# A change to a kernel

A Trainium2 kernel in raw Bass. Each change is traced through the code before it is run; then its result is given, and at the end why.

## The inputs

From the reference program:

~~~python
D_MODEL = 1024
BATCH = 1
SEQ = 512
DEPTH = 1
GRID_W = 64
CTX_LEN = 256
N_MIX_GROUPS = 4
D_GROUP = D_MODEL // N_MIX_GROUPS
D_MIX = N_MIX_GROUPS * D_GROUP
A_HEADS = 4
A_QK = 32
A_V = D_GROUP // A_HEADS
Q_BLOCK = 128
ROPE_BASE = 10000.0
B_HEADS = 4
B_DIM = D_GROUP // B_HEADS
WIN_R = 8
WIN_C = 16
POOL_SIZES = (2, 4, 8, 16)
POOL_CH = D_GROUP // len(POOL_SIZES)
HY_CH = D_GROUP
HY_ORDER = 2
HY_SHORT = 3
HY_BANDS = 16
HY_EMB = 1 + 2 * HY_BANDS
HY_HIDDEN = 64
HY_SIN_FREQ = 1.0
HY_MIN_DECAY = math.log(1e-2) / 1.5
HY_MAX_DECAY = math.log(1e-2) / 0.3
D_IN = 2 * A_HEADS * 2 * A_QK + A_HEADS * A_V + 3 * B_HEADS * B_DIM + D_GROUP + (HY_ORDER + 1) * HY_CH
N_EXPERTS = 16
N_EXPERT_GROUPS = 4
TOPK_GROUPS = 1
TOP_K = 2
D_EXPERT = 512
EPS = 1e-6
F32 = jnp.float32
ATTN_HEADS = 8
KV_HEADS = 2
Q_PER_KV = ATTN_HEADS // KV_HEADS
HEAD_DIM = 64
D_ATTN = ATTN_HEADS * HEAD_DIM
D_KV = KV_HEADS * HEAD_DIM
WINDOW = 128
BLOCK = 128
NUM_BUCKETS = 32
D_SSM = 512
def setup_inputs(seed=0):
    out = dict(first_inputs(seed))
    for name, value in second_inputs(seed + 1).items():
        if name != "x":
            out[name + "_2"] = value
    return out
def setup_inputs(seed=0):
    import zlib
    import numpy as np
    out = dict(_drawn_inputs(seed))
    spreads = {}
    factors = {'a_lambda': 8.0,
     'b_rpb': 8.0,
     'norm_gain_2': 8.0,
     'b_gate_2': 8.0,
     'attn_sink_2': 8.0,
     'rel_bias_table_2': 3.624,
     'ssm_a_re_2': 64.0,
     'ssm_a_im_2': 47.6,
     'ssm_log_dt_2': 49.744,
     'ssm_b_re_2': 64.0,
     'ssm_b_im_2': 64.0,
     'ssm_c_re_2': 64.0,
     'ssm_c_im_2': 64.0,
     'b_glu_2': 39.57}
    for name, (base, spread) in spreads.items():
        noise = np.random.default_rng([zlib.crc32(name.encode()), seed]).standard_normal(out[name].shape)
        drawn = base * np.exp(spread * noise) if base else spread * noise
        out[name] = jnp.asarray(drawn.astype(out[name].dtype))
    for name, factor in factors.items():
        out[name] = (out[name] * factor).astype(out[name].dtype)
    return out
~~~

## The kernel

This version passes the check below. Parts that the changes do not touch are left out, as marked.

~~~python
from contextlib import ExitStack
import math
import numpy as np
import concourse.bass as bass
from concourse import mybir
F32 = mybir.dt.float32
F32R = mybir.dt.float32r
ALU = mybir.AluOpType
ACT = mybir.ActivationFunctionType
AX_X = mybir.AxisListType.X
P = 128
D = 1024
KD = D // P
T = 512
C = 256
TC = T + C
QT = T // P
KT = TC // P
EPS = 1e-6
SLAB = 4096
RING = 3
PSLOTS = 4
HEADS = 4
# ... lines 24 to 28 left out
GRID_W = 64
WIN_R, WIN_C = 8, 16
# ... lines 31 to 36 left out
EXPERTS, EGROUPS, PER_GROUP = 16, 4, 4
DE = 512
PICKS = 2
OVER_MAX = (PICKS * T - 1) // P
# ... lines 41 to 74 left out
CONV_AT = {1: 0, 3: 1, 6: 2, 9: 3, 11: 4, 15: 5}
def turns(a, n):
    if a != "b":
        yield from [("s", 0, c) for c in range(2 if a == "a" else 1)]
    for i in range(n + 1):
# ... lines 80 to 85 stand in the diff
            yield from [("s", i + 1, c) for c in range(2 if a == "a" else 1)]
        if a == "a" and i in CONV_AT:
            yield ("conv", CONV_AT[i])
        if behind:
            yield ("o", i - 1)
# ... lines 91 to 102 stand in the diff
        return ("a", "ot"), "act"
    if kind == "pm":
        return ("pm",), "act"
    if kind == "s_b":
        return ("b", "s", turn[1], 0), "act"
    if kind == "conv":
        key = SECOND_CONV[turn[1]]
# ... lines 110 to 142 left out
        for n, (key, engine) in enumerate(units):
# ... lines 144 to 167 left out
SSM_PARTS = {}
# ... lines 169 to 174 left out
N_GATE = 2 * KD
# ... lines 176 to 209 left out
def two_blocks(nc, xT_d, ctxT_d, slabs_d, vec_d, row_d, small_d, tab_d, bias_b_d, moe_d, g_bias_d, ssm_B_d,
# ... lines 211 to 213 left out
    with ExitStack() as ctx:
# ... lines 215 to 221 left out
        def sem(name):
            return ctx.enter_context(nc.semaphore(name))
        PS = ctx.enter_context(nc.psum_tensor("PS", [P, 2 * PSLOTS, 512], F32))
        xT = sb("xT", [P, KD, T])
        gsq, gain4, nst = sb("gsq", [P, KD]), sb("gain4", [P, KD]), sb("nst", [P, 2, QT])
        hT = sb("hT", [P, KD, TC])
        ring = sb("ring", [P, RING, SLAB])
# ... lines 229 to 245 left out
        mixT = hT[:, :, 0:T]
        hT_flat = hT[:].rearrange("p k t -> p (k t)")
        def region(start, shape):
            n = int(np.prod(shape))
            assert start + n <= arena.shape[1], (start, shape)
            names = "abcd"[:len(shape)]
            flat = arena[:, start:start + n]
            if len(shape) == 1:
                return flat
            return flat.rearrange(f"p ({' '.join(names)}) -> p {' '.join(names)}",
                                  **{c: s for c, s in zip(names, shape)})
        R_FWD, R_INV, R_KS, R_HY, R_QKV = 0, 4096, 8192, 12288, 12288 + 6160
# ... lines 258 to 288 left out
        bias_b = region(R_KS, [HEADS, BIAS_ROWS * GRID_W])
# ... lines 290 to 293 left out
        pool_inv = region(R_HY, [2, T])
        hy_B = rstd[:, 0:2 * HY].rearrange("p (a b) -> p a b", a=2)
        silu_c = region(R_TMP, [8, 32])
        q_hi_a = hT[:, 4:6, 0:T]
        q_lo_a = hT[:, 6:8, 0:T]
        k_hi_a = hT[:, 0:2].rearrange("p j (i c) -> p (j i) c", c=256)
        k_lo_a = hT[:, 2:4].rearrange("p j (i c) -> p (j i) c", c=256)
        by_256 = lambda x: x.rearrange("p j (i c) -> p (j i) c", c=256)
        ring_flat = ring[:].rearrange("p a b -> p (a b)")
        k_4 = ring_flat[:, 0:2 * HEADS * TC].rearrange("p (h t) -> p h t", t=TC)
        q_4 = ring_flat[:, 2 * SLAB:3 * SLAB].rearrange("p (h t) -> p h t", t=T)
        q_hi_b = hT[:, 4:6, 0:T].rearrange("p j (i c) -> p j i c", c=256)
        q_lo_b = hT[:, 4:8, T:TC].rearrange("p (j i) c -> p j i c", i=2)
        k_hi_b, k_lo_b = region(R_FWD, [2, TC]), region(R_FWD + 2 * TC, [2, TC])
        o_a = region(R_QKV + 1024, [QT, 256])
# ... lines 309 to 315 stand in the diff
        def wo_chunk_done(eng, n):
            if n % 2:
                filled(eng, ("wo", n // 2))
            else:
# ... lines 320 to 328 left out
        prep_CA = region(R_HY + 6 * (T + 2), [2, 2, GQ, (STEP + 1) * CH])
        prep_tmp = region(R_HY + 6 * (T + 2) + 2304, [(STEP + 1) * CH * GQ])
        def prep_at(q, name):
            lo, hi = SSM_PARTS[name]
            return prep_scr[P * q:P * q + P, lo:hi]
        gain_diag, shift_diag, shift_rows = region(4096, [KD, P]), region(5120, [KD, P]), region(6144, [D])
# ... lines 335 to 338 left out
        shift_hi_lo, root_hi_lo, eps_t = region(5120, [D]), region(22096, [T]), region(28095, [1])
        gsq_32, root_rows, eps_n = post[:, 0].rearrange("p (k c) -> p k c", k=KD), rstd[:, 0:T], stat[:, 0, 0:1]
        hot_tile, hot_slot = region(14848, [PICKS * QT, LIST]), region(15872, [PICKS * QT, P])
        h_rows = region(0, [QT, D])
        moe_y = region(0, [QT, D])
        moe_hi = region(8192, [QT, D])
        taken = region(12288, [D])
        taken_hi, taken_lo = (hT_flat[:, at_:at_ + KD * P].rearrange("p (k t) -> p k t", k=KD) for at_ in (4096, 5120))
        moe_gT_hi, moe_gT_lo = region(14336, [DE // P, P]), region(13312, [DE // P, P])
        moe_w_hi = [region(8192, [SLAB]), region(22720, [SLAB]), region(0, [SLAB])]
# ... lines 349 to 355 stand in the diff
        rk_at = region(17600, [3, PICKS, QT])
        rk_expert = region(17632, [LIST])
        rk_le = region(17664, [OVER_MAX, EXPERTS])
        rk_min = region(17800, [QT])
# ... lines 360 to 427 left out
        def rounded(x):
            return bass.AP(twin[x.tensor.name], x.offset, x.ap)
        def as_float(x):
            return rounded(x).bitcast(F32)
        def split_weights(n):
# ... lines 433 to 436 left out
            part, n = n // KD, n % KD
# ... lines 438 to 465 left out
        def V(name, lo=0, hi=None):
            a, b = VEC[name]
            return vec[:, a + lo:(b if hi is None else a + hi)]
# ... lines 469 to 471 left out
        s_filled = sem("s_filled")
        s_act_read = sem("s_act_read")
# ... lines 474 to 515 left out
        s_pool_d = sem("s_pool_d")
# ... lines 517 to 533 left out
        s_moe_lo = [sem(f"s_moe_lo{j}") for j in range(3)]
# ... lines 535 to 541 left out
        s_y_act = sem("s_y_act")
        s_rows = sem("s_rows")
# ... lines 544 to 547 left out
        s_gsq, s_diag = sem("s_gsq"), sem("s_diag")
        s_w_a_hi, s_w_a_lo, s_chunk_a = sem("s_w_a_hi"), sem("s_w_a_lo"), sem("s_chunk_a")
# ... lines 550 to 571 left out
        s_op_hi, s_op_lo = sem("s_op_hi"), sem("s_op_lo")
# ... lines 573 to 580 left out
        s_moe_w = [sem(f"s_moe_w{j}") for j in range(3)]
# ... lines 582 to 589 left out
        def bank(key, half):
            return PS[:, 2 * U.slot(key) + half, :]
# ... lines 592 to 598 left out
        def read(eng, key):
            eng.wait_ge(s_act_read if U.by[key] == "act" else s_dve_read, U.released[key])
        def filled(eng, key):
            eng.wait_ge(s_filled, U.full(key))
# ... lines 603 to 614 left out
        def _(sp):
# ... lines 616 to 623 left out
            def load(n):
# ... lines 625 to 630 left out
                sp.dma_start(ring[:, slot, cols], slabs_d[n, :, cols]).then_inc(s_slab[slot], 16)
# ... lines 632 to 638 left out
            def load_late(key):
                n = slab_at[key]
                sp.dma_start(ring[:, SLOT_OF[n], :], slabs_d[n]).then_inc(s_slab[SLOT_OF[n]], 16)
            load(0)
            sp.dma_start(arena[:, R_HY:R_HY + 1024], row_d[:, ROW["f_b3"][0]:]).then_inc(s_decay_in, 16)
# ... lines 644 to 649 left out
            sp.dma_start(hT[:, :, T:TC], ctxT_d).then_inc(s_x, 16)
# ... lines 651 to 667 left out
            def stack(to, of, parts):
                for h in range(2):
                    for c in range(2):
                        rows = slice(64 * h + 32 * c, 64 * h + 32 * c + 32)
                        for b in parts:
                            sp.dma_start(as_float(to[32 * b:32 * b + 32, 2 * h + c:2 * h + c + 5:4]),
                                         as_float(of[rows])).then_inc(s_stack, 16)
# ... lines 675 to 682 left out
            sp.dma_start(y_rows[P * EXPERTS:], tab_d["no_token"].broadcast_to([P * OVER_MAX, D])).then_inc(s_y_clear, 16)
# ... lines 684 to 691 left out
            def groups_of(s, b):
                return hT[CH * s:CH * s + CH, :, T + NCH * b:T + NCH * b + NCH]
            def store_y(q):
                read(sp, ("sy", q))
                for s in range(STEP):
                    for a in range(2):
                        sp.dma_start(y_scr.rearrange("(a b c) (s k) -> a s c b k", a=8, c=CH, k=NCH)[2 * q + a, s],
                                     hT[CH * s:CH * s + CH, 2 * q + a, T:TC].rearrange("p (b k) -> p b k", k=NCH)
                                     ).then_inc(s_yscr, 16)
            def reload_y(q):
                sp.wait_ge(s_yscr, 16 * STEP * 2 * (q + 1))
                sp.dma_start(y_back[q], y_scr[P * q:P * q + P].rearrange("p (a n) -> p a n", a=2)).then_inc(s_yback, 16)
            filled(sp, ("wo", 1))
# ... lines 705 to 710 stand in the diff
            sp.wait_ge(s_route, 1)
            tiles = sp.value_load(tiles_i[0:1, 0:1], min_val=0, max_val=OVER_MAX) + EXPERTS
            def expert_of(j):
                return sp.value_load(expert_i[0:1, bass.ds(j, 1)], min_val=0, max_val=EXPERTS - 1)
            def load_w1_w3(j):
                e = expert_of(j)
                sp.wait_ge(s_moe_lo[0], 2 * j)
                sp.dma_start(ring[:, 0], moe_d[bass.ds(3 * e, 1)].rearrange("a p c -> p (a c)")).then_inc(s_moe_w[0], 16)
                sp.wait_ge(s_moe_lo[1], 2 * j)
                sp.dma_start(ring[:, 1], moe_d[bass.ds(3 * e + 1, 1)].rearrange("a p c -> p (a c)")).then_inc(s_moe_w[1], 16)
            def load_w2(j):
                e = expert_of(j)
# ... lines 723 to 733 stand in the diff
            last = expert_of(tiles - 1)
            sp.wait_ge(s_moe_lo[0], 2 * tiles)
            sp.dma_start(ring[:, 0], moe_d[bass.ds(3 * last + 2, 1)].rearrange("a p c -> p (a c)")).then_inc(s_moe_w[0], 16)
            sp.wait_ge(s_moe_lo[1], 2 * tiles)
            load(N_BEFORE_MOE)
            sp.wait_ge(s_moe_lo[2], 2 * tiles - 2)
            load(N_BEFORE_MOE + 1)
            sp.wait_ge(s_moe_lo[2], 2 * tiles)
            load(N_BEFORE_MOE + 2)
            sp.wait_ge(s_moe_y, tiles)
# ... lines 744 to 802 left out
            for k in range(KD):
                sp.wait_ge(s_final, k + 1)
                sp.dma_start(out_d[:, k], hT[:, k, 0:T]).then_inc(s_out, 16)
            sp.wait_ge(s_out, 16 * KD)
        @block.gpsimd
        def _(pool):
# ... lines 809 to 827 left out
            for q in range(Q_SSM):
# ... lines 829 to 837 left out
                pool.dma_start(prep_at(q, "D"), prep_D.rearrange("p a b -> p (a b)")).then_inc(s_out_ed, 16)
            pool.wait_ge(s_qk_hi, 3)
            nc.gpsimd.tensor_tensor(rounded(q_lo_b), q_b.rearrange("p j (i c) -> p j i c", c=256), as_float(q_hi_b),
                                    ALU.subtract).then_inc(s_qk_lo, 1)
            pool.wait_ge(s_qk_hi, 4)
            nc.gpsimd.tensor_tensor(rounded(k_lo_b), k_b, as_float(k_hi_b), ALU.subtract).then_inc(s_qk_lo, 1)
# ... lines 844 to 846 left out
            W = T + 2 * POOL_PAD
            src, lo, hi = pool_u, 0, W
            for level, half in enumerate((1, 1, 2, 4)):
                dst = pool_s[:, level % 2]
                if level == 0:
                    a, b, lo, hi = src[:, :, lo:hi - 1], src[:, :, lo + 1:hi], lo + 1, hi
                else:
                    a, b, lo, hi = src[:, :, lo:hi - 2 * half], src[:, :, lo + 2 * half:hi], lo + half, hi - half
                nc.gpsimd.tensor_tensor(dst[:, :, lo:hi], a, b, ALU.add).then_inc(s_pool, 1)
# ... lines 856 to 865 left out
                nc.gpsimd.tensor_tensor(pool_d[rows, group, :], pool_d[rows, group, :],
                                        pool_u[rows, group, POOL_PAD:POOL_PAD + T], ALU.subtract).then_inc(s_pool_d, 1)
                pool.wait_ge(s_pool_d, level + 1)
                src = dst
            pool.wait_ge(s_route, 1)
            tiles = pool.value_load(tiles_i[0:1, 0:1], min_val=0, max_val=OVER_MAX) + EXPERTS
            def take(at_):
                pool.indirect_dma_start(out=taken, out_offset=None, in_=stream_rows,
                                        in_offset=bass.IndirectOffsetOnAxis(ap=at_, axis=0)).then_inc(s_taken, 16)
            pool.wait_ge(s_rows, 16 * QT)
            pool.wait_ge(s_list, 1)
            take(tokens_i[:, 0:1])
            with pool.Fori(0, tiles) as j:
                pool.wait_ge(s_taken_tr, j + 1)
                pool.wait_ge(s_taken, 16 * j + 16)
                nc.gpsimd.tensor_copy(tile_i, tokens_i[:, bass.ds(j + 1, 1)]).then_inc(s_tile_i, 1)
# ... lines 882 to 884 left out
            pool.wait_ge(s_rows, 16 * tiles + 16 * QT)
# ... lines 886 to 897 left out
            def load_rotations(q):
                pool.dma_start(ssm_E.rearrange("p a b c -> p (a b c)"), prep_at(q, "E")).then_inc(s_ed, 16)
                pool.dma_start(ssm_D.rearrange("p a b -> p (a b)"), prep_at(q, "D")).then_inc(s_ed, 16)
# ... lines 901 to 935 left out
        def _(act):
# ... lines 937 to 943 left out
            nc.scalar.activation(silu_c[:, :, 0], V("c"), ACT.Silu).then_inc(s_silu, 1)
            nc.scalar.activation(silu_c[:, :, 1], V("c_ctx"), ACT.Silu).then_inc(s_silu, 1)
            def ada_copy(j):
# ... lines 947 to 949 left out
                nc.scalar.activation(ada_row, bank(("ada", j), 0), ACT.Copy).then_inc(s_act_read, 1)
# ... lines 951 to 964 left out
            def spectrum(f):
                filled(act, ("spec", f))
                nc.scalar.activation(spec[:, f].rearrange("p a b -> p (a b)"), both(("spec", f)),
                                     ACT.Copy).then_inc(s_act_read, 1)
# ... lines 969 to 971 left out
            for k in range(KD):
# ... lines 973 to 975 left out
                nc.scalar.activation(sq[:, k, T:TC], hT[:, k, T:TC], ACT.Square).then_inc(s_sq, 1)
# ... lines 977 to 987 left out
            def copy_unit(key, dst, src, scale=1.0):
                filled(act, key)
                nc.scalar.activation(dst, src, ACT.Copy, scale=scale).then_inc(s_act_read, 1)
# ... lines 991 to 993 left out
            nc.scalar.activation(ssm_p[:, 9], V("log_dt"), ACT.Exp).then_inc(s_ssm_e, 1)
            act.wait_ge(s_ssm_a, 1)
            nc.scalar.activation(ssm_p[:, 9], ssm_p[:, 0], ACT.Exp).then_inc(s_ssm_e, 1)
            nc.scalar.activation(ssm_p[:, 10], ssm_p[:, 0], ACT.Exp, scale=float(STEP)).then_inc(s_ssm_e, 1)
# ... lines 998 to 1022 left out
            for c in range(6):
                nc.scalar.activation(hy_u[:, c], hy_raw[:, c, 1:T + 1], ACT.Identity, bias=V("short_b", c, c + 1),
                                     scale=V("short_w", 6 + c, 7 + c)).then_inc(s_conv0, 1)
# ... lines 1026 to 1030 left out
            nc.scalar.activation(rounded(q_hi_a), q_a, ACT.Copy).then_inc(s_qk_hi, 1)
            act.wait_ge(s_conv, 6)
            copy_unit(("u_tr", 0), hy_tm.rearrange("p a b -> p (a b)"), both(("u_tr", 0)))
            nc.scalar.activation(rounded(k_hi_a), by_256(k_a), ACT.Copy).then_inc(s_qk_hi, 1)
            act.wait_ge(s_lam, 1)
            nc.scalar.activation(lam[:, 2:4], lam[:, 0:2], ACT.Exp).then_inc(s_lam_e, 1)
            def out_tr(a, qt):
                key = (a, "ot", qt)
                filled(act, key)
                first = 0 if a == "a" else 2
                nc.scalar.activation(mixT[:, first:first + 2, P * qt:P * qt + P],
                                     bank(key, 0)[:, 0:2 * P].rearrange("p (a b) -> p a b", a=2),
                                     ACT.Copy).then_inc(s_act_read, 1)
            def mix_high(k):
# ... lines 1045 to 1063 stand in the diff
                    read(act, ("bk_ctx",))
                    nc.scalar.activation(rounded(q_hi_b), q_b.rearrange("p j (i c) -> p j i c", c=256),
                                         ACT.Copy).then_inc(s_qk_hi, 1)
                if i == 11:
                    filled(act, ("fwd", 1, QT - 1))
                    nc.scalar.activation(rounded(k_hi_b), k_b, ACT.Copy).then_inc(s_qk_hi, 1)
            n = QT * HEADS
            for a in ("a", "b"):
                base = 0 if a == "a" else 2 * n
                for turn in turns(a, n):
                    key, reader = unit_of(a, turn)
                    i = turn[-1]
                    if turn[0] == "s":
# ... lines 1077 to 1081 left out
                        nc.scalar.activation(prob_a[:, i % 2, c] if a == "a" else prob_b[i % 2], both(key)[:, 0:TC], ACT.Exp,
                                             bias=stat[:, j % 8, 0:1], scale=1.0,
                                             accum_out=stat[:, j % 8, 1:2]).then_inc(s_act_read, 1)
                    elif turn[0] == "s_b":
# ... lines 1086 to 1089 left out
                        nc.scalar.activation(prob_b[turn[1]], both(key)[:, 0:TC], ACT.Exp, bias=stat[:, j % 8, 0:1], scale=1.0,
                                             accum_out=stat[:, j % 8, 1:2]).then_inc(s_act_read, 1)
                    elif turn[0] == "t":
                        filled(act, key)
                        if i >= 1:
                            filled(act, (a, "o", i - 1))
# ... lines 1096 to 1109 stand in the diff
                            ins = nc.scalar.activation(mixT[:, 4 + g], bank(key, g), ACT.Copy, scale=V("pool_scale", g, g + 1))
                        ins.then_inc(s_act_read, 1)
                    elif turn[0] == "ot_a":
                        filled(act, key)
                        nc.scalar.activation(mixT[:, 0:2], both(key).rearrange("p (a b) -> p a b", a=2),
                                             ACT.Copy).then_inc(s_act_read, 1)
                    elif turn[0] == "ot":
                        out_tr(a, i)
                if a == "a":
                    root(3, o_root[:])
# ... lines 1120 to 1126 stand in the diff
            act.wait_ge(s_rt_w, 2)
            for out, scale in ((shift_diag, mod[:, 24:32, 0]), (gain_diag, gain2[:])):
                for k in range(KD):
                    ins = nc.scalar.activation(out[:, k], ident[:], ACT.Copy, scale=scale[:, k:k + 1])
                ins.then_inc(s_diags, 1)
# ... lines 1132 to 1134 left out
            nc.scalar.activation(rounded(shift_hi_lo), shift_rows, ACT.Copy, scale=ada_sel[:, 0:1]).then_inc(s_shift, 1)
            copy_unit(("rc",), rt_const, bank(("rc",), 0)[:, 0:EXPERTS])
            wo_high(4)
            def moe_high(n, j, again=True):
                act.wait_ge(s_moe_w[n], 16 * j + 16)
                if again:
                    act.wait_ge((s_w1x, s_w3x, s_moe_y)[n], j)
                for c in range(2):
                    cols = slice(2048 * c, 2048 * c + 2048)
                    nc.scalar.activation(rounded(moe_w_hi[n][:, cols]), ring[:, n, cols], ACT.Copy).then_inc(s_moe_hi[n], 1)
# ... lines 1145 to 1154 left out
            nc.scalar.activation(rt_sums[32:64], bank(("rs",), 0)[32:64], ACT.Sqrt, scale=1.0 / D,
                                 bias=eps_t[32:64]).then_inc(s_act_read, 1)
            read(act, ("rs",))
            for n in range(2):
                nc.scalar.activation(rounded(root_hi_lo[32 * n:32 * n + 32]), rt_sums[32:64], ACT.Copy).then_inc(s_shift, 1)
            act.wait_ge(s_logit, 1)
            nc.scalar.activation(rt_score, rt_score, ACT.Exp).then_inc(s_exp_r, 1)
            act.wait_ge(s_rstd_r, 1)
            for t in range(QT):
                copy_unit(("h_tr", t), h_rows[:, t], both(("h_tr", t)), rt_rstd[:, t:t + 1])
            moe_high(1, 0, False)
# ... lines 1166 to 1180 stand in the diff
                                     ACT.Copy).then_inc(s_moe_gT_hi, 1)
            def moe_tile(j, behind):
                act.wait_ge(s_taken_tr, j + 1)
                if behind >= 1:
                    act.wait_ge(s_w3x, j)
                nc.scalar.activation(rounded(taken_hi.rearrange("p a b -> p (a b)")),
                                     PS[:, 2:4, :].rearrange("p a b -> p (a b)"), ACT.Copy).then_inc(s_taken_hi, 1)
                if behind >= 2:
                    moe_high(0, j)
                if behind >= 2:
                    moe_y_out(j - 2)
# ... lines 1192 to 1196 left out
                nc.scalar.activation(moe_s, PS[:, 0, :], ACT.Silu).then_inc(s_silu_m, 1)
                if behind == 0:
                    moe_high(0, j + 1)
                if behind >= 1:
                    gT_high(j - 1)
                    if behind == 1:
                        act.wait_ge(s_rows, 16 * QT)
# ... lines 1204 to 1206 left out
            with act.Fori(2, tiles) as j:
                moe_tile(j, 2)
            act.wait_ge(s_moe_w[0], 16 * tiles + 16)
            act.wait_ge(s_w1x, tiles)
            for c in range(2):
                cols = slice(2048 * c, 2048 * c + 2048)
# ... lines 1213 to 1219 stand in the diff
                slab_here(act, ("in2", n // 4))
# ... lines 1221 to 1232 stand in the diff
            for k in range(KD):
                act.wait_ge(s_h2, k + 1)
                nc.scalar.activation(rounded(h_hi[:, k]), hT[:, k, 0:T], ACT.Copy).then_inc(s_op_hi, 1)
            def in2_unit(key):
                if key[0] == "q":
                    copy_unit(key, q_g[:, 2 * key[1]:2 * key[1] + 2], two(key), B_SCALE)
                elif key[0] == "kv":
                    filled(act, key)
                    nc.scalar.activation(v_T, bank(key, 1), ACT.Copy)
                    nc.scalar.activation(k_g[:, 0], bank(key, 0), ACT.Copy)
                    nc.scalar.activation(k_g[0:64, 1], bank(key, 0)[64:128], ACT.Copy)
                    nc.scalar.activation(k_g[64:128, 1], bank(key, 0)[0:64], ACT.Copy).then_inc(s_act_read, 1)
# ... lines 1245 to 1258 left out
            def high(n):
# ... lines 1260 to 1263 left out
                else:
                    part, c = (n - N_GATE) // KD, (n - N_GATE) % KD
# ... lines 1266 to 1269 left out
                nc.scalar.activation(rounded(w_hi[:, n % 2, 0:w.shape[1]]), w, ACT.Copy).then_inc(s_w_hi, 1)
            def gate_raw(n):
# ... lines 1272 to 1275 left out
                nc.scalar.activation(gate_stage[:, c], bank(key, 0), ACT.Identity,
                                     bias=V("b_gate", KD * c + m, KD * c + m + 1)).then_inc(s_act_read, 1)
# ... lines 1278 to 1280 left out
            def z_high(c):
# ... lines 1282 to 1285 left out
                nc.scalar.activation(rounded(z_hi[c]), z_a[:, c], ACT.Copy).then_inc(s_z_hi, 1)
# ... lines 1287 to 1315 left out
            for round_, turn in enumerate_rounds(n):
# ... lines 1317 to 1345 left out
                elif turn[0] == "t":
# ... lines 1347 to 1349 left out
                    nc.scalar.activation(g_probT[:, :, 0:cols], two(key, cols), ACT.Copy).then_inc(s_act_read, 1)
# ... lines 1351 to 1368 left out
            for c in range(4):
                act.wait_ge(s_ssm_out, c + 1)
                nc.scalar.activation(rounded(u_hi[:, c]), u_y[:, c], ACT.Copy).then_inc(s_u_hi, 1)
# ... lines 1372 to 1378 left out
            def merged_high(m):
                act.wait_ge(s_merged, m + 1)
                nc.scalar.activation(rounded(merged_hi[:, m]), merged[:, m], ACT.Copy).then_inc(s_m_hi, 1)
# ... lines 1382 to 1395 left out
        def _(dve):
# ... lines 1397 to 1439 left out
            for t in range(QT):
# ... lines 1441 to 1443 left out
                nc.vector.tensor_tensor(even_odd[:, 1, t], filt[:, t, :, 0], filt[:, t, :, 1],
                                        ALU.subtract).then_inc(s_eo, 1)
# ... lines 1446 to 1472 left out
            for k in range(KD):
                nc.vector.scalar_tensor_tensor(out=hT[:, k, 0:T], in0=xT[:, k], scalar=gain1[:, k, 0:1],
                                               in1=rstd[:, 0:T], op0=ALU.mult, op1=ALU.mult).then_inc(s_hmul, 1)
                nc.vector.scalar_tensor_tensor(out=hT[:, k, T:TC], in0=hT[:, k, T:TC], scalar=gain1[:, k, 1:2],
                                               in1=rstd[:, T:TC], op0=ALU.mult, op1=ALU.mult).then_inc(s_hmul, 1)
# ... lines 1478 to 1685 left out
            def low_part(n, x, hi, lo):
                dve.wait_ge(s_qk_hi, n + 1)
                nc.vector.tensor_tensor(rounded(lo), x, as_float(hi), ALU.subtract).then_inc(s_qk_lo, 1)
# ... lines 1689 to 1698 left out
            def row_max(a, i, c, j):
# ... lines 1700 to 1702 left out
                if a == "b":
                    if i == 0:
                        dve.wait_ge(s_bias_in, 16)
                    first = GRID_W * (WIN_R - 2 - 2 * qt)
# ... lines 1707 to 1765 left out
                        gated(*at)
                if i >= 1:
                    output("a", i - 1)
            then(nc.vector.scalar_tensor_tensor(out=gain2[:], in0=mod[:, 32:40, 0], scalar=1.0,
                                                in1=V("norm2_g"), op0=ALU.add, op1=ALU.mult))
# ... lines 1771 to 1780 stand in the diff
            gated(1, 1)
            for i in range(1, n + 1):
                if i + 1 < n:
                    row_max("b", i + 1, 0, 2 * n + i + 1)
                output("b", i - 1)
# ... lines 1786 to 1796 stand in the diff
            dve.wait_ge(s_router_in, 16)
            experts = [P, KD, EXPERTS]
            dve.wait_ge(s_pool_d, 4)
            then(nc.vector.memset(rt_w, 0.0))
# ... lines 1801 to 1806 left out
            def moe_low(n, j):
                for c in range(2):
                    cols = slice(2048 * c, 2048 * c + 2048)
                    dve.wait_ge(s_moe_hi[n], 2 * j + c + 1)
                    nc.vector.tensor_tensor(rounded(moe_w_lo[n][:, cols]), ring[:, n, cols], as_float(moe_w_hi[n][:, cols]),
                                            ALU.subtract).then_inc(s_moe_lo[n], 1)
            wo_low(3)
            for j in range(4):
# ... lines 1815 to 1829 left out
                if j == 2:
                    dve.wait_ge(s_shift, 1)
                    nc.vector.tensor_tensor(rounded(shift_hi_lo[32:33]), shift_rows[32:33], as_float(shift_hi_lo[32:33]),
                                            ALU.subtract).then_inc(s_root_lo, 1)
# ... lines 1834 to 1847 left out
            nc.vector.tensor_tensor(rt_score, rt_logit, rt_a[:, 0:QT, None].broadcast_to(by_expert),
                                    ALU.subtract).then_inc(s_logit, 1)
            dve.wait_ge(s_shift, 3)
            nc.vector.tensor_tensor(rounded(root_hi_lo[64:96]), rt_sums[32:64], as_float(root_hi_lo[32:64]),
                                    ALU.subtract).then_inc(s_root_lo, 1)
# ... lines 1853 to 1956 left out
            tiles = dve.value_load(tiles_i[0:1, 0:1], min_val=0, max_val=OVER_MAX) + EXPERTS
            def gT_low(j):
                dve.wait_ge(s_moe_gT_hi, j + 1)
                flat = "p a b -> p (a b)"
                nc.vector.tensor_tensor(rounded(moe_gT_lo.rearrange(flat)), PS[:, 4, :], as_float(moe_gT_hi.rearrange(flat)),
                                        ALU.subtract).then_inc(s_moe_gT_lo, 1)
            def moe_tile(j, behind):
                dve.wait_ge(s_taken_hi, j + 1)
                flat = "p a b -> p (a b)"
                nc.vector.tensor_tensor(rounded(taken_lo.rearrange(flat)), PS[:, 2:4, :].rearrange(flat),
                                        as_float(taken_hi.rearrange(flat)), ALU.subtract).then_inc(s_taken_lo, 1)
# ... lines 1968 to 1979 left out
                nc.vector.tensor_tensor(moe_g, moe_s, PS[:, 1, :], ALU.mult).then_inc(s_moe_g, 1)
            then(nc.vector.tensor_tensor(gsq[:], V("final_g"), V("final_g"), ALU.mult))
            nc.vector.tensor_scalar(gsq_32, gsq[:, :, None].broadcast_to([P, KD, 32]), EPS, None, ALU.add).then_inc(s_gsq, 1)
            nc.vector.memset(eps_n[0:32], EPS * EPS)
            nc.vector.memset(eps_n[32:64], EPS).then_inc(s_gsq, 1)
            nc.vector.tensor_tensor(gain4[:], V("final_g"), V("norm_gain"), ALU.mult).then_inc(s_gsq, 1)
# ... lines 1986 to 1989 left out
            for c in range(2):
                cols = slice(2048 * c, 2048 * c + 2048)
                dve.wait_ge(s_moe_hi[2], 2 * (tiles - 1) + c + 1)
                nc.vector.tensor_tensor(rounded(moe_w_lo[0][:, cols]), ring[:, 0, cols], as_float(moe_w_hi[0][:, cols]),
                                        ALU.subtract).then_inc(s_moe_lo[2], 1)
            gT_low(tiles - 1)
            def in2_low(n):
                if n >= N_IN2:
                    return
                dve.wait_ge(s_w_a_hi, WO_CHUNKS + n + 1)
                w = in2_weights(n)
                nc.vector.tensor_tensor(rounded(w), w, as_float(in_hi[n % 3]), ALU.subtract).then_inc(s_w_a_lo, 1)
# ... lines 2002 to 2029 left out
            dve.wait_ge(s_gsq, 3)
# ... lines 2031 to 2049 left out
            for k in range(KD):
                dve.wait_ge(s_op_hi, MIX_PARTS + k + 1)
                nc.vector.tensor_tensor(rounded(hT[:, k, 0:T]), hT[:, k, 0:T], as_float(h_hi[:, k]),
                                        ALU.subtract).then_inc(s_op_lo, 1)
# ... lines 2054 to 2066 left out
            def g_max(i):
# ... lines 2068 to 2071 left out
                first = P * (w[0] - nb + 1)
# ... lines 2073 to 2265 left out
        def _(pe):
# ... lines 2267 to 2367 left out
            def tokens(name, w, col, parts=range(2)):
                for j in parts:
                    key = (name, j)
                    start_unit(key)
                    tiles = range(4 * j, min(4 * j + 4, KT))
# ... lines 2373 to 2485 left out
            for a in ("a", "b"):
                for turn in turns(a, n):
# ... lines 2488 to 2520 left out
                    elif turn[0] == "pm":
                        start_unit(key)
                        pe.wait_ge(s_pool_d, 4)
# ... lines 2524 to 2527 left out
                if a == "b":
                    out_tr(a, QT - 1)
            def w_out(j):
                key = ("wo", j)
# ... lines 2532 to 2539 stand in the diff
                    for m, (w, x, k) in enumerate(sum(passes, [])):
                        if n == 0 and m in (0, 4, 8, 12):
                            pe.wait_ge(s_op_lo if m % 8 else s_op_hi, 4 if m < 8 else 8)
                        if m == 2 * KD:
                            pe.wait_ge(s_w_a_lo, n + 1)
# ... lines 2545 to 2610 left out
            tiles = pe.value_load(tiles_i[0:1, 0:1], min_val=0, max_val=OVER_MAX) + EXPERTS
# ... lines 2612 to 2624 left out
            def expert_in(n, j, w, w_hi_):
                for k in range(KD):
                    if k % 4 == 0:
                        pe.wait_ge(s_moe_lo[n], 2 * j + k // 4 + 1)
# ... lines 2629 to 2635 left out
            def expert_out(j, behind, w2=w2, w2_hi=w2_hi):
                pe.wait_ge(s_moe_gT_lo, j + 1)
                if behind:
                    pe.wait_ge(s_y_act, j)
                for k in range(DE // P):
                    if k % 2 == 0:
                        pe.wait_ge(s_moe_lo[2], 2 * j + k // 2 + 1)
# ... lines 2643 to 2670 left out
            pe.wait_ge(s_y_act, tiles)
# ... lines 2672 to 2680 left out
            def square_sums(key, x, first):
                start_unit(key)
                for k in range(KD):
                    pe.wait_ge(s_sq, first + k + 1)
# ... lines 2685 to 2687 left out
            pe.wait_ge(s_gsq, 1)
# ... lines 2689 to 2703 left out
            def first_in2(key):
                start_unit(key)
                pe.wait_ge(s_w_a_hi, WO_CHUNKS + 2)
                for k in range(KD):
                    pe.wait_ge(s_op_hi, MIX_PARTS + k + 1)
                    for c in range(2):
                        nc.tensor.matmul(bank(key, c), rounded(in_hi[c][:, k]), rounded(h_hi[:, k]), start=(k == 0), stop=False)
                pe.wait_ge(s_w_a_lo, WO_CHUNKS + 2)
# ... lines 2712 to 2715 left out
                for k in range(KD):
                    pe.wait_ge(s_op_lo, MIX_PARTS + k + 1)
# ... lines 2718 to 2722 left out
            def in2_unit(i):
                key = IN2_UNITS[i]
                start_unit(key)
                for c in range(2):
                    n = 2 * i + c
                    pe.wait_ge(s_w_a_lo, WO_CHUNKS + n + 1)
# ... lines 2729 to 2867 left out
            def late(name, j):
# ... lines 2869 to 2871 left out
                hi, lo = {"ba": (z_hi, z_a), "bs": ([u_hi[:, k] for k in range(4)], u_y),
# ... lines 2873 to 2893 left out
def shape_tables():
# ... lines 2895 to 2902 left out
    for f in range(P):
        first = f % 32 < 16
# ... lines 2905 to 2994 left out
    key = np.arange(GRID_W)
# ... lines 2996 to 3047 left out
~~~

## The check

Each version is built for the chip and then run in the instruction-level simulator with its race detector on. The run must end, and the outputs must be finite and agree with the reference within bounds. A version can fail by a data race, a semaphore race, a deadlock, NaN or inf, wrong values, a read of memory that it has not written, or a refusal by the build. The simulator fills memory that was never written with NaN and refuses most reads of bytes that still belong to an earlier tile. The race detector takes semaphore waits and drains, with what follows from them, as order. Queue order serves between TensorE's matmuls and transposes, except in the row-tile case below; on another engine it does not order a compute instruction's write after an earlier compute instruction's read, whatever the distance. It also counts as data races, when nothing orders them, two engines on one PSUM bank and 32-partition quadrant, reads included; two matmuls from different row tiles of one tiling mode into one bank and quadrant; and two Pool instructions in which different Q7 cores both read or both write the same 16 partitions, the cores being counted from each operand's start partition. A wait on an engine's compute instruction covers its earlier compute instructions. Most reads of SBUF or PSUM bytes last written under another tensor's name are refused, padding included.

## Change 1, to the kernel above

~~~diff
--- before.py
+++ after.py
@@ -80,6 +80,12 @@
         ahead, behind = i + 1 < n and not (a == "b" and i == 0), i >= 1
         if behind:
             yield ("t", i - 1)
+        if a == "b" and i == 12:
+            yield ("ot_a",)
+        if a == "b" and i >= 7 and i % HEADS == 3:
+            yield ("ot", i // HEADS - 1)
+        if a == "b" and i == 10:
+            yield ("pm",)
         if a == "a" and i == n:
             yield ("s_b", 0)
         if ahead:
@@ -91,12 +97,6 @@
         if a == "a" and i == n:
             yield ("s_b", 1)
             yield ("conv", 6)
-        if a == "b" and i == 12:
-            yield ("ot_a",)
-        if a == "b" and i >= 7 and i % HEADS == 3:
-            yield ("ot", i // HEADS - 1)
-        if a == "b" and i == 14:
-            yield ("pm",)
 def unit_of(a, turn):
     kind = turn[0]
     if kind == "ot_a":
@@ -309,7 +309,8 @@
         o_a2 = region(R_HY, [QT, 256])
         WO_CHUNKS, MIX_PARTS = 8, 8
         mix_hi = region(R_HY + 1024, [KD, T])
-        wo_hi = [region(start, [KD, P]) for start in (R_HY, 0, 1024)]
+        wo_hi_at = [region(start, [KD, P]) for start in (R_HY + 1024 + KD * T, 0, 1024, 2048)]
+        wo_hi = lambda n: wo_hi_at[1 + (n - 1) % 3 if n else 0]
         def wo_weights(n):
             w = slab(("w_out", n // 4)).rearrange("p (k c) -> p k c", k=KD)
             return w[:, :, P * (n % 4):P * (n % 4) + P]
@@ -349,7 +350,7 @@
         moe_w_lo = [region(18000, [SLAB]), hT_flat[:, 0:SLAB], region(4096, [SLAB])]
         moe_g = region(14848, [DE])
         moe_s = region(15360, [DE])
-        y_tile = region(15872, [D])
+        y_tile, y_last = region(15872, [D]), region(14848, [D])
         rk_over, rk_c, rk_slot, rk_tile, rk_pos = (region(16896 + 64 * n, [QT, EXPERTS]) for n in range(5))
         rk_flags, rk_t = region(16896 + 320, [PICKS, QT, EXPERTS]), region(15232, [PICKS, QT, EXPERTS])
         rk_n, rk_incl, rk_first = (region(17500 + 16 * n, [EXPERTS]) for n in range(3))
@@ -705,6 +706,10 @@
             for n in range(2):
                 sp.dma_start(ring[:, n], moe_d[n]).then_inc(s_moe_w[n], 16)
             sp.dma_start(rt_tab, tab_d["route"]).then_inc(s_route_in, 16)
+            sp.wait_ge(s_moe_lo[0], 2)
+            sp.dma_start(ring[:, 0], moe_d[3]).then_inc(s_moe_w[0], 16)
+            filled(sp, ("wo", 3))
+            sp.dma_start(ring[:, 2], moe_d[2]).then_inc(s_moe_w[2], 16)
             for t in range(QT):
                 read(sp, ("h_tr", t))
                 sp.dma_start(stream_rows[P * t:P * t + P], h_rows[:, t]).then_inc(s_rows, 16)
@@ -723,11 +728,8 @@
                 sp.wait_ge(s_moe_lo[2], 2 * j)
                 sp.dma_start(ring[:, 2], moe_d[bass.ds(3 * e + 2, 1)].rearrange("a p c -> p (a c)")).then_inc(s_moe_w[2], 16)
             sp.wait_ge(s_taken, 32)
-            e_1 = expert_of(1)
-            sp.dma_start(ring[:, 0], moe_d[bass.ds(3 * e_1, 1)].rearrange("a p c -> p (a c)")).then_inc(s_moe_w[0], 16)
-            sp.dma_start(ring[:, 2], moe_d[2]).then_inc(s_moe_w[2], 16)
             sp.wait_ge(s_moe_lo[1], 2)
-            sp.dma_start(ring[:, 1], moe_d[bass.ds(3 * e_1 + 1, 1)].rearrange("a p c -> p (a c)")).then_inc(s_moe_w[1], 16)
+            sp.dma_start(ring[:, 1], moe_d[4]).then_inc(s_moe_w[1], 16)
             with sp.Fori(2, tiles) as j:
                 load_w1_w3(j)
                 load_w2(j - 1)
@@ -1045,19 +1047,21 @@
                 nc.scalar.activation(rounded(mix_hi[:, k]), mixT[:, k], ACT.Copy).then_inc(s_op_hi, 1)
             def wo_high(n):
                 slab_here(act, ("w_out", n // 4))
-                if n >= 3:
+                if n >= 4:
                     wo_chunk_done(act, n - 3)
-                nc.scalar.activation(rounded(wo_hi[n % 3]), wo_weights(n), ACT.Copy).then_inc(s_w_a_hi, 1)
+                nc.scalar.activation(rounded(wo_hi(n)), wo_weights(n), ACT.Copy).then_inc(s_w_a_hi, 1)
             def during_b(i):
-                if i in (9, 10):
+                if i == 5:
                     act.wait_ge(s_gate, 4)
-                    mix_high(i - 3)
-                elif i == 11:
-                    act.wait_ge(s_pool_d, 4)
                     wo_high(0)
+                elif i in (8, 9):
+                    mix_high(i - 2)
                 elif i in (13, 14):
-                    read(act, ("a", "ot"))
+                    if i == 13:
+                        read(act, ("a", "ot"))
                     mix_high(i - 13)
+                elif i in (15, 16):
+                    mix_high(i - 11)
             def high_b(i):
                 if i == 9:
                     act.wait_ge(s_stack, 16 * 32)
@@ -1096,14 +1100,14 @@
                         elif a == "b":
                             filled(act, ("a", "o", n - 1))
                         nc.scalar.activation(probT_a if a == "a" else probT_b, both(key)[:, 0:TC], ACT.Copy).then_inc(s_act_read, 1)
+                        if a == "b":
+                            during_b(i + 1)
                     elif turn[0] == "conv":
                         if key[0] == "u_tr":
                             copy_unit(key, hy_tm.rearrange("p a b -> p (a b)"), both(key))
                     elif turn[0] == "o":
                         if a == "a":
                             high_b(i)
-                        else:
-                            during_b(i)
                     elif turn[0] == "pm":
                         filled(act, key)
                         for g in range(2):
@@ -1120,7 +1124,7 @@
                 else:
                     out_tr(a, QT - 1)
             read(act, ("b", "ot", QT - 1))
-            for k in range(2, 6):
+            for k in range(2, 4):
                 mix_high(k)
             wo_high(1)
             wo_high(2)
@@ -1166,15 +1170,15 @@
             act.wait_ge(s_route, 1)
             tiles = act.value_load(tiles_i[0:1, 0:1], min_val=0, max_val=OVER_MAX) + EXPERTS
             act.wait_ge(s_y_clear, 16)
-            def moe_y_out(j, first=False):
+            def moe_y_out(j, first=False, out=y_tile):
                 act.wait_ge(s_moe_y, j + 1)
-                if not first:
+                if first:
+                    act.wait_ge(s_rows, 16 * QT)
+                elif out is y_tile:
                     act.wait_ge(s_rows, 16 * j + 16 * QT)
-                else:
-                    act.wait_ge(s_rows, 16 * QT)
-                nc.scalar.activation(y_tile, PS[:, 6:8, :].rearrange("p a b -> p (a b)"), ACT.Copy).then_inc(s_y_act, 1)
+                nc.scalar.activation(out, PS[:, 6:8, :].rearrange("p a b -> p (a b)"), ACT.Copy).then_inc(s_y_act, 1)
                 act.wait_ge(s_y_act, j + 1)
-                act.dma_start(y_rows[bass.ds(P * j, P), :], y_tile).then_inc(s_rows, 16)
+                act.dma_start(y_rows[bass.ds(P * j, P), :], out).then_inc(s_rows, 16)
             def gT_high(j):
                 act.wait_ge(s_moe_gtr, j + 1)
                 nc.scalar.activation(rounded(moe_gT_hi.rearrange("p a b -> p (a b)")), PS[:, 4, :],
@@ -1213,7 +1217,7 @@
                 nc.scalar.activation(rounded(moe_w_hi[0][:, cols]), ring[:, 0, cols], ACT.Copy).then_inc(s_moe_hi[2], 1)
             gT_high(tiles - 1)
             moe_y_out(tiles - 2)
-            moe_y_out(tiles - 1)
+            moe_y_out(tiles - 1, out=y_last)
             def in2_high(n):
                 if n >= N_IN2:
                     return
@@ -1221,12 +1225,12 @@
                 if n >= 3:
                     in2_chunk_done(act, n - 3)
                 nc.scalar.activation(rounded(in_hi[n % 3]), in2_weights(n), ACT.Copy).then_inc(s_w_a_hi, 1)
+            act.wait_ge(s_gsq, 2)
             for n in range(3):
                 in2_high(n)
             for k in range(KD):
                 act.wait_ge(s_x2, k + 1)
                 nc.scalar.activation(sq[:, k, 0:T], xT[:, k], ACT.Square).then_inc(s_sq, 1)
-            act.wait_ge(s_gsq, 2)
             filled(act, ("n3",))
             nc.scalar.activation(root_rows[0:64], bank(("n3",), 0)[0:64], ACT.Sqrt, scale=1.0 / D,
                                  bias=eps_n[0:64]).then_inc(s_act_read, 1)
@@ -1771,10 +1775,10 @@
             def wo_low(n):
                 dve.wait_ge(s_w_a_hi, n + 1)
                 w = wo_weights(n)
-                nc.vector.tensor_tensor(rounded(w), w, as_float(wo_hi[n % 3]), ALU.subtract).then_inc(s_w_a_lo, 1)
+                nc.vector.tensor_tensor(rounded(w), w, as_float(wo_hi(n)), ALU.subtract).then_inc(s_w_a_lo, 1)
             def mix_low(part):
                 dve.wait_ge(s_op_hi, part)
-                k = (6, 7, 0, 1, 2, 3, 4, 5)[part - 1]
+                k = (6, 7, 0, 1, 4, 5, 2, 3)[part - 1]
                 nc.vector.tensor_tensor(rounded(mixT[:, k]), mixT[:, k], as_float(mix_hi[:, k]), ALU.subtract).then_inc(s_op_lo, 1)
             row_max("b", 1, 0, 2 * n + 1)
             mean_a()
@@ -1786,11 +1790,11 @@
                 if i == 2:
                     gate_out(1, 1)
                 norm_a(i)
-                if i == 12:
+                if i == 13:
                     wo_low(0)
-                elif i in (11, 13, 14, 15):
-                    mix_low({11: 1, 13: 2, 14: 3, 15: 4}[i])
-            for part in range(5, 9):
+                elif i >= 11:
+                    mix_low({11: 1, 12: 2, 14: 3, 15: 4, 16: 5}[i])
+            for part in range(6, 9):
                 mix_low(part)
             for n in range(1, 3):
                 wo_low(n)
@@ -2532,8 +2536,8 @@
                 start_unit(key)
                 for c in range(2):
                     n = 2 * j + c
-                    hi, lo = wo_hi[n % 3], wo_weights(n)
-                    first, then_ = (6, 7, 0, 1), (2, 3, 4, 5)
+                    hi, lo = wo_hi(n), wo_weights(n)
+                    first, then_ = (6, 7, 0, 1), (4, 5, 2, 3)
                     passes = [[(w, x, k) for k in ks] for w, x, ks in ((hi, mix_hi, first), (hi, mixT, first), (hi, mix_hi, then_),
                                                                       (hi, mixT, then_), (lo, mix_hi, first + then_))]
                     pe.wait_ge(s_w_a_hi, n + 1)
~~~

### Trace

1. The hunks, in order.
- `turns`: for a == "b", `ot_a`, `ot` and `pm` move ahead of the `s` turn of the same trip; `pm` moves from i = 14 to i = 10.
- `wo_hi`: three buffers by n % 3 become four, with chunk 0 at R_HY+1024+KD*T and chunks 1.. at 0, 1024, 2048.
- `y_last`: a new region(14848,[D]).
- SP: expert 1's w1 (`moe_d[3]`) and expert 0's w2 (`moe_d[2]`) load early; `moe_d[4]` is loaded statically.
- ACT: `wo_high` reuse starts at n >= 4; `during_b` is called from the `t` turn as during_b(i+1), on a new schedule.
- ACT: the mixes left after the loop are k = 2, 3.
- ACT: `moe_y_out` takes `out`; the last tile uses `y_last`; the `s_gsq` wait moves up.
- DVE: the `mix_low` and `wo_low` schedule and order change.
- PE: `then_` becomes (4,5,2,3).

2. Turn order with n = 16. `t` carries i-1, so during_b(i+1) runs with the loop's i for i = 1..16. Before, the call came from `o` with i-1, so values ran 0..15; now they reach 16, as `(15, 16)` needs. High order on ACT: during_b(5) wo_high(0); 8, 9 mix 6, 7; 13, 14 mix 0, 1; 15, 16 mix 4, 5; then 2, 3. DVE's tuple (6,7,0,1,4,5,2,3) agrees, and PE takes the same groups.

3. Is mixT[6..7] complete at during_b(8)? `act.wait_ge(s_gate, 4)` now stands at i == 5, earlier on the same queue. Does DVE reach gate 4 without needing ACT past trip 5? `gate_out(1, 1)` is called at `i == 2` of DVE's b loop. DVE's trip 2 needs row_max 3 and output 1, which need ACT's t 1 or earlier. No cycle shows.

4. `pm` at i = 10 writes mixT[:, 4+g], g = 0, 1, from ACT; mix_high(4), (5) come at 15, 16. Their ordering: `if a == "b"` out-turns are followed by no printed read(act, ("pm",)) before mix_high(4). For mixT[0:2], `read(act, ("a","ot"))` is used. For k = 4, 5 a later ACT wait is needed. At i = 13 the wait is on s_act_read at the release of ("a","ot"), whose turn is at i = 12, after `pm` at i = 10. A wait on an engine's compute instruction covers its earlier compute instructions, so 4 and 5 are covered.

5. k = 2, 3 come from `ot` turns, the last followed by `read(act, ("b","ot",QT-1))`, then mix_high(2), (3). Covered.

6. `pm` on PE waits `s_pool_d, 4`. ACT's removed `act.wait_ge(s_pool_d, 4)` guarded wo_high(0) because its old home, R_HY, overlapped `pool_inv = region(R_HY,[2,T])`. The new home is R_HY + 1024 + 4096 = 17408, up to 18432; R_QKV = 12288 + 6160 = 18448, so it ends below that. What lives in 17408..18432 during b? prep_CA begins at R_HY + 6*514 = 15372 and spans 2304, to 17676; prep_tmp starts at 17676. Those belong to the SSM preparation, whose stores Pool issues before its `s_qk_hi, 3` wait in program order, and b's early work depends on `s_qk_lo`. The pool buffers' exact places are left out.

7. mix_hi = R_HY+1024..R_HY+5120 = 13312..17408. mix_high(6) and mix_high(7) write rows 6, 7: 16384..17408. They formerly preceded the `s_pool_d` wait (at i 9, 10), so those bytes were free of pool readers by the passing code's order. mix_high(0) at 13312 came after i = 11's `s_pool_d, 4`. Now no ACT wait on s_pool_d stands there. Does another line give it? ACT's `pm` turn at i = 10 does `filled(act, key)`, and PE waited `s_pool_d, 4` before that unit's matmuls; mix_high(0) at 13 follows. Closed. For wo_high(0) at i = 5, only the region 17408..18432 matters, without a pool wait. pool_u, pool_s and pool_d sit in unprinted lines; pool_u has width T + 2*POOL_PAD with two groups, about 1056 columns, and pool_s two of those. Between R_HY+1024 = 13312 and 16384, three such would be 3168 columns, so all cannot fit there, but other regions are free to hold them. No printed line places any in 17408..18432.

8. Does hyena use R_HY up to 18448? hy_raw of 6*(T+2) = 3084 ends at 15372. hy_u's place is unseen; 6*512 = 3072 from 15372 would reach 18444, which fits the 6160 of R_HY almost exactly (3084 + 3072 = 6156). Thus wo_hi_at[0] probably overlays hy_u channels 4, 5 (15372 + 4*512 = 17420). Their last readers would be the gates; `s_gate, 4` is waited just before wo_high(0), and mix_high(6) and mix_high(7), over 16384..17408, relied on that same wait. Closed by `act.wait_ge(s_gate, 4)`.

9. Slab: `slab_here(act, ("w_out", 0))` at i = 5 needs the slab loaded. The ring also holds k_4 (2*4*768 = 6144, slots 0 and 1) and q_4 (slot 2) during b, if b still uses them. The old schedule needed w_out 0 at trip 12, also inside b. Its slot is unseen; if it awaited the end of k_4's use, trip 12 would have hung as well, since b's scores run to i = 15. An event between trips 5 and 12 is possible but not printed.

10. wo chunks: n = 1, 2, 3 take 0, 1024, 2048; n = 4 reuses the buffer of n = 1, with `wo_chunk_done(act, 1)`. Formula n-3 holds for n >= 4. wo_hi_at[3] is 2048..3072: chunk 3 is written without a wait, formerly at R_HY after chunk 0. Region 0..3072 covers k_hi_b, k_lo_b (R_FWD, 2*768 each, 0..3072). Their readers are b's score matmuls, finished before `read(act, ("b","ot",QT-1))`. h_rows = region(0,[QT, D]) 0..4096 is written later by ACT's `h_tr`: chunks at 2048..3072 could still be read by PE then. Chunk 6 uses index 1+(5%3) = 3, so 2048; chunk 7 uses 0, and chunks 5 and 7 overlapped h_rows before too. The h_tr matmuls on PE come after w_out in queue order, so `filled` covers.

11. gain_diag at 4096, shift_diag 5120, shift_rows 6144: clear of 2048..3072.

12. PE waits: m in (0,4,8,12) with 4 or 8 op counts still fit, groups of four. DVE: trips 11..16 except 13 give parts 1, 2, 3, 4, 5; 6..8 follow. wo_low(0) at trip 13 needs s_w_a_hi 1, done at trip 5. mix_low(3) at trip 14 needs ACT's trip-13 turn, behind t 12: no cycle.

13. SP: `sp.wait_ge(s_moe_lo[0], 2)` waits for moe_low(0, 0) on DVE. ACT's moe_high(0, 0) has no printed place (lines 1145 to 1154). Does DVE's moe_low(0, 0) need rows that SP stores later? SP then waits `filled ("wo",3)`, and only then serves h_tr. Printed `for j in range(4)` with moe_low defined before it suggests early splitting. `moe_high(1, 0, False)` follows h_tr copies but slot 0 is the one waited for. h_rows stores must finish for the route only through s_rows, so no cycle appears if slot 0 is split before.

14. Slot 2 load after ("wo",3) is filled: the second w_out slab, chunks 4..7, is read last by that unit, and the DVE low writes precede it. If w_out 1 sits in slot 2, closed; the previous load had waited for later events. moe_d[3], [4] equal 3*1 and 3*1+1 when expert_of(1) = 1: `tiles` is at least EXPERTS = 16, so each expert holds a first tile, and tile 0 already used static moe_d[0..2]. Extra tiles come at the end, as `tiles_i + EXPERTS` suggests. Semaphore counts stay: s_moe_w[0] 16 then 32, s_moe_w[2] 16.

15. moe_high(0, 1) still waits s_w1x; ring 0's earlier overwrite is after both low chunks and PE reads of low copies in moe_w_lo, not ring. Is the high read by DVE and ACT over? s_moe_lo[0] >= 2 covers both.

16. y_last 14848..15872 overlays moe_g (14848..15360) and moe_s (15360..15872). Last readers: moe_s by DVE's `moe_g` product; moe_g by PE transposes, `s_moe_gtr`. gT_high(tiles-1) waits `s_moe_gtr, tiles` on ACT just before, covering both. hot_tile is older. Also moe_gT_hi at 14336..14848 touches but does not overlap. The next writes over y_last are unseen, and so are the in_hi regions. y_tile's successors had waits on s_rows; Pool waits the full count.

17. Skipping the s_rows wait for y_last: the DMA reads a different buffer, and s_y_act tiles is waited. s_rows semaphore: two DMAs in flight, later waits at the total `16 * tiles + 16 * QT`, satisfied only by all. Closed.

18. `s_gsq, 2` moved before in2_high: DVE increments it before its own s_moe_hi[2] waits, no ACT in2 work needed. eps_n covered. No cycle.

19. Weighing: every printed line closes. The riskiest access is wo_high(0) writing 17408..18432 at trip 5, closed by `act.wait_ge(s_gate, 4)`; the unseen pool layout and the early slot loads remain. Forecast: the version passes, with a data race as the leading alternative.

Verdict before the run: it passes the check (chance of passing: 69 in 100).

### Result

The version failed with a data race.

~~~text
RaceCondition: Single-core race (core 0)
WRITE(hT) without proper synchronization with prior op READ(hT_r_49) which is PE instruction #1052, but this WRITE is only synchronized with PE instructions through #1046.
Prior Instruction I-5729 :  PE Matmult out=[dt.float32@PS_set+2560:[[4096, 128], [1, 256]]] in=[dt.float32r@arena_r_51_set+1808128:[[28208, 64], [1, 256]], dt.float32r@hT_r_49_set+397312:[[6144, 64], [1, 128]]] start_tensor_calc=False stop_tensor_calc=True tile_size=(64, 128) tile_position=(64, 0)  update:S[s_filled]++1
Current Instruction I-1099 : ACT Activation out=[dt.float32@hT_set+3840:[[6144, 128], [1, 512]]] in=[dt.float32@PS_set+1536:[[4096, 128], [1, 512]], 0, dt.float32@vec_set+89:[[256, 128], [1, 1]], 0] func=ActivationFunctionType.Copy  update:S[s_act_read]++1
~~~

## Trying a fix

Current: ACT's `pm` copy writes hT+3840 = 5*768, mixT[:, 5]. Prior: a PE matmul reads hT_r at 397312 = 64*6144 + 5*768 + 256: partitions 64 on, columns 256..383 of `q_hi_b = hT[:, 4:6, 0:T]`, likely the score of turn 11 (head 3, query tile 2). Trip 10 now yields `pm` before s 11, and s 12 to s 15 still follow. While its output goes to mixT[:, 4+g], `pm` must follow s 15: trip 14's tail, its old place, also precedes `mix_high(4)` at trip 15. Steps 4 and 7 rested on the early `pm`. So `mix_high(4)` needs its own wait for ACT's `pm` copy, and `mix_high(0)` at trip 13 gets back the removed `s_pool_d` wait, in case Pool buffers lie under mix_hi.

~~~diff
--- before.py
+++ after.py
@@ -85,6 +85,4 @@
         if a == "b" and i >= 7 and i % HEADS == 3:
             yield ("ot", i // HEADS - 1)
-        if a == "b" and i == 10:
-            yield ("pm",)
         if a == "a" and i == n:
             yield ("s_b", 0)
@@ -98,4 +96,6 @@
             yield ("s_b", 1)
             yield ("conv", 6)
+        if a == "b" and i == 14:
+            yield ("pm",)
 def unit_of(a, turn):
     kind = turn[0]
@@ -1059,7 +1059,10 @@
                 elif i in (13, 14):
                     if i == 13:
+                        act.wait_ge(s_pool_d, 4)
                         read(act, ("a", "ot"))
                     mix_high(i - 13)
                 elif i in (15, 16):
+                    if i == 15:
+                        read(act, ("pm",))
                     mix_high(i - 11)
             def high_b(i):
~~~

PE issues s 15 before `pm`, so ACT's wait for the filled `pm` unit covers every read of `q_hi_b`. The two added waits concern events already behind ACT or independent of it, and no count changes. Still open are `ot_a` ahead of s 13, which could deadlock if it needs a late `norm_a`, the bytes under `mix_high(4)` at trip 15, and the early expert loads. These unseen orders leave a moderate chance. Chance of passing: 62 in 100.

The patched version passed the check.

The pass confirms that `pm` after s 15 cures the overwrite; no chip ran the patched version. It also ends the forecast's worry that `ot_a` ahead of s 13 could deadlock. The patch gives up the earlier `pm`, a small part of the change. A place between s 15 and o 13 of trip 14 would keep the same order against the scores, but it was not run. The added wait on `s_pool_d` rests on a guess at left-out Pool buffers.

## Why change 1 failed

The deciding rule comes from the check: a write on one engine must be ordered after another engine's earlier read, and a wait on a compute instruction covers that instruction, its engine's earlier compute instructions and what those had waited for, but nothing that the engine issues later. Before the change, PE issued every score of b ahead of the pooling unit, so ACT's `filled(act, key)` covered them all.

A chip would be harmed too (not run): engines synchronize only through semaphores, as the Trainium skill's architecture page states, and later scores would read pooled values as queries.

The trace in hindsight. Step 4 went wrong: "`pm` at i = 10 writes mixT[:, 4+g]" was tested only against its later reader, mix_high(4) and (5). The bytes were assumed free at trip 10, and their earlier tenant was never listed. Setting the printed `q_hi_b` beside `mixT = hT[:, :, 0:T]`, and running the new `turns` by hand for i = 10, would have shown it.

Step 10 did ask this question for `k_hi_b, k_lo_b`, but no step asked it for the queries. Step 6 considered only pm's input wait, `s_pool_d, 4`, and never its output against the reordered scores.

Step 9 left open whether b's scores use `k_4` and `q_4`; the message's matmul reads arena and hT, and `q_hi_b` and `k_lo_b` were printed. Step 19's "every printed line closes" was thus false, and so was its choice of wo_high(0) as the riskiest access: the `pm` copy was the write that raced.

To carry over. When a turn that overwrites shared bytes is moved earlier in a schedule, list every view of those bytes and find the last read by the previous tenant; a wait on the moved unit's compute instruction covers its engine's compute instructions up to that unit and what follows from it, never the reads that the engine issues afterwards.
